# Gated two-branch layer with chunked linear attention, prompt and decode tokens

A Trainium2 kernel in raw Bass, and a series of changes to it. Each change is traced through the code, then its result is given.

The kernel runs 130 weight steps of two units each; Sync loads the units into four `raw` slots, Scalar writes their rounded part to `whi`, Vector writes the remainder to `wlo`, and the tensor engine adds three products per block into PSUM. Vector reads the sums out of the banks, Scalar applies copies, roots and sigmoids, and Pool does squares, gates and masks. In the `S_VA` and `S_ZA` steps the eight decode sequences are handled one at a time: `s0` holds four old states, `s0_hi`, `s0_lo` and `q_x` feed the tensor engine, `new_state` updates the state in place, and `finish` stores it. Counting semaphores such as `units_used`, `lo_ready`, `acc_read`, `old_hi`, `old_lo`, `kv_done` and `oq_done` order the engines, and DMA loads are awaited in multiples of 16.

## The inputs

The reference program's inputs, by name, type and shape:

~~~text
x_prompt: float32 [1, 256, 2048]
x_sample: float32 [8, 8, 2048]
p_prompt: float32 [1, 1, 256, 256]
p_sample: float32 [1, 8, 8, 256]
state_gla: float32 [1, 8, 4, 128, 256]
g_pre: float32 [1, 2048]
w_in: float32 [1, 2048, 10256]
g_v: float32 [1, 1024]
w_s: float32 [1, 4, 128, 128]
b_s: float32 [1, 4, 128]
w_a2: float32 [1, 16, 512]
b_a: float32 [1, 512]
g_o: float32 [1, 4, 256]
w_pa: float32 [1, 1024, 2048]
w_pb: float32 [1, 1024, 2048]
w_o: float32 [1, 2048, 2048]
g_post: float32 [1, 2048]
w_pg: float32 [1, 2048, 2048]
w_pe: float32 [1, 256, 2048]
~~~

## The kernel

This version passes the check below. Parts that the changes do not touch are left out, as marked.

~~~python
from contextlib import ExitStack, contextmanager
import concourse.bass as bass
import numpy as np
from concourse import mybir
F32, F32R, I32 = mybir.dt.float32, mybir.dt.float32r, mybir.dt.int32
ACT = mybir.ActivationFunctionType
ALU = mybir.AluOpType
P = 128
D = 2048
SEQ, CHUNK = 256, 128
DEC_B, DEC_L = 8, 8
DEC = DEC_B * DEC_L
T = SEQ + DEC
EA = EB = D // 2
HA, HB = 4, 4
DV, DK = EB // HB, EB // HB // 2
RANK, TAU, EPS = 16, 16.0, 1e-6
PLE = 256
KX = D // P
KE = EA // P
UK = 8
BLK = 32
NBLK = SEQ // BLK
MID = BLK // 2 - 1
QR = 2 * DEC_L
GRP = 4
S_K = 0
S_Q = S_K + HB
S_V = S_Q + HB
S_ZB = S_V + KE
S_VA = S_ZB + KE
S_ZA = S_VA + KE
S_U = S_ZA + KE
S_GATE = S_U + KE
S_WO = S_GATE + 3 * KX
S_PE = S_WO + KX
S_PG = S_PE + 2
STEPS = S_PG + KX
UNITS = 2 * STEPS
C_GPRE, C_GV, C_GO, C_BA, C_GPOST, C_PARAMS = 0, KX, KX + KE, KX + 2 * KE, KX + 2 * KE + HB, 2 * KX + 2 * KE + HB
C_ID, C_ONE, C_ATT, C_ATS, C_RESET, C_SEL = 0, P, 2 * P, 3 * P, 3 * P + DEC, 3 * P + DEC + T
C_CONSTS = C_SEL + DEC
class Tally:
    def __init__(self, sem, value=0):
        self.sem, self.base, self.k = sem, value, 0
    @property
    def value(self):
        return self.base + self.k
    def up(self, ins):
        ins.then_inc(self.sem, 1)
        self.k += 1
    def next(self, eng, n=1):
        self.k += n
        eng.wait_ge(self.sem, self.value)
@contextmanager
def repeat(eng, n, per):
    starts = {t: t.value for t in per}
    with eng.Fori(0, n) as i:
        for t, by in per.items():
            t.base, t.k = starts[t] + by * i, 0
        yield i
        for t, by in per.items():
            assert t.k == by, (t.sem, t.k, by)
    for t, by in per.items():
        t.base, t.k = starts[t] + by * n, 0
def build(nc, A, O):
    ctx = ExitStack()
    with ctx:
        XC = 8
        XB = KX // XC
        def sem(name):
            return ctx.enter_context(nc.semaphore(name))
        KB = 1024
        start = -(-nc.sbuf_base // 64) * 64
        SMALL = 19 * KB + 256
        total = 188 * KB + SMALL
        ctx.enter_context(nc.sbuf_tensor("arena", [P, (total + start - nc.sbuf_base + 3) // 4 + 1], F32))
        def at(name, off, shape, dtype=F32):
            assert off + int(np.prod(shape[1:])) * 4 <= total, name
            return nc.alloc_sbuf_tensor_at(name, shape, dtype, offset=start + off)
        W0, XG0, M0, Y0, X0, C0 = 0, 48 * KB, 88 * KB, 128 * KB, 168 * KB, 188 * KB
        TB = T * 4
# ... lines 83 to 112 left out
        QW = P - QR
# ... lines 114 to 156 left out
        def col(c, i):
            return par[:, c + i:c + i + 1]
        bank = [ctx.enter_context(nc.psum_tensor(f"bank{b}", [P, 512], F32)) for b in range(8)]
        VT_BANKS = ((6, 7), (2, 3), (6, 7))
        OP_BANKS = ((6, 7), (2, 3))
        PE_BANKS = ((4, 5, 6, 7), (0, 1, 2, 3), (4, 5, 6, 7), (0, 1, 2, 3))
        VAT_BANKS = ((2, 3), (6, 7), (2, 3))
        O_NORM = tuple(S_ZA + 5 + 2 * h for h in range(HB))
        D64, D128, DDEC = NBLK, NBLK + 4, NBLK + 5
        PG_BANKS = (6, 7)
        NORM_BANK = 3
        H_WITH = (0, 2, 5, 9, KX)
# ... lines 169 to 211 left out
        yb_full = sem("yb_full")
        y_full, y_rounded, y_split = sem("y_full"), sem("y_rounded"), sem("y_split")
        m_full, m_rounded, m_split = sem("m_full"), sem("m_rounded"), sem("m_split")
        p_loaded, p_rounded, p_split = sem("p_loaded"), sem("p_rounded"), sem("p_split")
        xr_loaded = [sem(f"xr_loaded{c}") for c in range(4)]
        pe_read = sem("pe_read")
        sum_last, hn_ready = sem("sum_last"), sem("hn_ready")
        h_full, h_rounded, h_split = sem("h_full"), sem("h_rounded"), sem("h_split")
        out_ready, out_stored = sem("out_ready"), sem("out_stored")
        dve_own, act_own, pool_own = sem("dve_own"), sem("act_own"), sem("pool_own")
        block = ctx.enter_context(nc.Block())
        @block.sync
        def _(sp):
            def load_x(c):
                sp.dma_start(x_sb[:, XB * c:XB * c + XB, :], A["x_t"][:, XB * c:XB * c + XB, :])\
                  .then_inc(x_loaded[c], 16)
            def load_unit(q):
                sp.dma_start(raw[:, q], A["w_units"][q]).then_inc(raw_loaded[q], 16)
            for half in range(2):
                for c in range(XC // 2):
                    load_x(XC // 2 * half + c)
                    if half == 0 and c == 0:
                        sp.dma_start(par[:, :], A["params"]).then_inc(par_loaded, 16)
                        sp.dma_start(wr_raw[:], A["w_alr"]).then_inc(alrw_loaded, 16)
                load_unit(2 * half)
                load_unit(2 * half + 1)
            for dst, name in ((con, "consts"), (wst, "w_s_t"), (wsb, "w_s_dec"), (bs, "b_s_rows")):
                sp.dma_start(dst[:], A[name]).then_inc(consts_loaded, 16)
            for n in range(2):
                sp.dma_start(wa2[RANK * n:RANK * n + RANK, :], A["w_a2"]).then_inc(consts_loaded, 16)
            with sp.Fori(1, UNITS // 4) as i:
                for q in range(4):
                    sp.wait_ge(lo_ready, 4 * i + (q - 3))
                    sp.dma_start(raw[:, q], A["w_units"][4 * i + q]).then_inc(raw_loaded[q], 16)
        @block.scalar
        def _(act):
            sig_t, m_full_t, out_t = Tally(sig_done), Tally(m_full), Tally(out_ready)
            def copy_o_prompt(n):
                act.wait_ge(op_done, n + 1)
                for c in range(2):
                    i = 4 * n + 2 * c
                    act.activation(o_sb[:, i:i + 2, 0:SEQ],
                                   bank[OP_BANKS[n][c]][:, :].rearrange("p (i t) -> p i t", i=2), ACT.Copy)\
                       .then_inc(op_copied, 1)
            def split_hi(s, i=None):
                for half in range(2):
                    q = 2 * (s % 2) + half
                    turn = 16 * ((s + 2) // 2 + 1)
                    used = 2 * (s + 2) + half - 3
                    act.wait_ge(raw_loaded[q], turn if i is None else 16 * i + turn)
                    act.wait_ge(units_used, used if i is None else 4 * i + used)
                    act.activation(whi[:, q], raw[:, q], ACT.Copy).then_inc(hi_ready, 1)
            act.wait_ge(att_zeroed, 1)
            act.activation(small["warm"][0:1, 1:2], att1[0:1, 0, 0:1], ACT.Copy).then_inc(tables_loaded, 1)
            act.wait_ge(par_loaded, 16)
            for k in range(KX):
                if k == XB:
                    act.wait_ge(alrw_loaded, 16)
                    act.activation(wr[:, :, 0:RANK], wr_raw[:], ACT.Copy).then_inc(alr_hi, 1)
                if k % XB == 0:
                    act.wait_ge(x_loaded[k // XB], 16)
                act.activation(xhi[:, k, :], x_sb[:, k, :], ACT.Copy, scale=col(C_GPRE, k)).then_inc(x_rounded, 1)
                if k % 8 == 7:
                    for q in (k // 8 * 2, k // 8 * 2 + 1):
                        act.wait_ge(raw_loaded[q], 16)
                        act.activation(whi[:, q], raw[:, q], ACT.Copy).then_inc(hi_ready, 1)
            def root(n, out, x):
                act.wait_ge(var_ready, n)
                act.activation(out, x, ACT.Sqrt).then_inc(r_ready, 1)
            for s in range(S_K, S_V):
                split_hi(s)
                if s == S_K:
                    act.activation(squares[:, 8:16, :], x_sb[:, 8:16, :], ACT.Square).then_inc(squared, 1)
                if s == S_K + 1:
                    root(1, r_tok[:, :], tmp[:, 0, :])
# ... lines 287 to 291 left out
            act.wait_ge(spans_ready, 4)
            act.activation(q_dec[:], cum[:], ACT.Exp, scale=1 / TAU).then_inc(exps_ready, 1)
            act.activation(k_mid[:], q_mid[:], ACT.Exp, scale=-1 / TAU).then_inc(exps_ready, 1)
            act.wait_ge(exps_ready, 2)
# ... lines 296 to 300 left out
            def sigmoid(s):
                act.wait_ge(acc_read, s + 1)
                sig_t.up(act.activation(sig[:, s % 2, :], tmp[:, s % 2, :], ACT.Sigmoid))
            def copy_banks(dst, banks, rows, done):
                for c, b in enumerate(banks):
                    act.activation(dst[:, 512 * c:512 * c + 512], bank[b][0:rows, :], ACT.Copy).then_inc(done, 1)
            for t, s in enumerate(range(S_ZB, S_VA)):
                split_hi(s)
                sigmoid(s)
                if t == 0:
                    act.wait_ge(att_done, 1)
                    act.wait_ge(att_masked, 3)
                    for sub in range(2):
                        r0, r1 = 2 * BLK * sub, 2 * BLK * sub + BLK
                        part = bank[6][:, :].rearrange("p (c h t) -> p c h t", c=2, h=HB)
                        for c, dst in enumerate((att0, att1)):
                            act.activation(dst[r0:r1, :, r1:r1 + BLK], part[r0:r1, c, :, BLK * sub:BLK * sub + BLK],
                                           ACT.Copy).then_inc(att_copied, 1)
                    part = bank[7][:, :].rearrange("p (c h t) -> p c h t", c=2, h=HB)
                    for c, dst in enumerate((att0, att1)):
                        act.activation(dst[0:64, :, 64:P], part[0:64, c, :, :], ACT.Copy).then_inc(att_copied, 1)
                    act.activation(att0[:, :, P:SEQ], bank[2][:, :].rearrange("p (h t) -> p h t", h=HB), ACT.Copy)\
                       .then_inc(att_copied, 1)
                if t == 1:
                    v_new = v_sb[:, :, SEQ:T].rearrange("p i (b t) -> p i b t", t=DEC_L)
                    k_new = k_dec[:, :, SEQ:T].rearrange("p i (b t) -> p i b t", t=DEC_L)
                    for n in (0, 2):
                        act.activation(v_x[:, :, :, n, :].bitcast(F32R), v_new, ACT.Copy).then_inc(x_hi_parts, 1)
                    for n in (0, 1):
                        act.activation(k_x[:, :, :, n, :].bitcast(F32R), k_new, ACT.Copy).then_inc(x_hi_parts, 1)
                    act.wait_ge(kdt_done, 1)
                    copy_banks(kd_t[:].rearrange("p c n -> p (c n)"), (4, 5), P, kdt_copied)
# ... lines 333 to 348 left out
            def root_o(h):
                root(3 + h, r_o[:, h, :], r_o[:, h, :])
            def load_s0(b):
                act.dma_start(s0[:, b % 4], A["s0"][b].rearrange("h d v -> d h v")).then_inc(s0_loaded[b % 4], 16)
            def finish(b):
                act.wait_ge(st_ready, HB * (b + 1))
                act.dma_start(O["st_dec"][b].rearrange("h d v -> d h v"), s0[:, b % 4]).then_inc(s0_stored[b % 4], 16)
            def old_state_hi(b):
                act.wait_ge(s0_loaded[b % 4], 16 * (b // 4 + 1))
                act.wait_ge(q_zeroed, 1)
                if b:
                    act.wait_ge(oq_done, b)
                act.activation(s0_hi[:], s0[:, b % 4], ACT.Copy).then_inc(old_hi, 1)
                q_b = q_dec[:, :, SEQ + DEC_L * b:SEQ + DEC_L * b + DEC_L]
                act.activation(q_x[:, :, QW:QW + DEC_L], q_b, ACT.Copy).then_inc(old_hi, 1)
            for c, s in enumerate(range(S_VA, S_ZA)):
                if c:
                    old_state_hi(c - 1)
                split_hi(s)
                if c == 0:
                    copy_o_prompt(1)
                    for b in range(4):
                        load_s0(b)
                if c >= 2:
                    finish(c - 2)
                if 3 <= c < 7:
                    act.wait_ge(s0_stored[c - 3], 16)
                    load_s0(c + 1)
            for b, s in enumerate(range(S_ZA, S_U)):
                if b == 0:
                    old_state_hi(DEC_B - 1)
                split_hi(s)
                if b == 0:
                    root(2, tmp[:, 2, :], tmp[:, 2, :])
                sigmoid(s)
                if b == 0:
                    finish(6)
                    act.wait_ge(oq_done, DEC_B)
                    copy_banks(oq, (2, 3), P, oq_copied)
                if b == 1:
                    act.wait_ge(o_done, 1)
                    act.activation(o_sb[:, :, SEQ:T], bank[6][:, :].rearrange("p (i t) -> p i t", t=DEC),
                                   ACT.Copy).then_inc(o_copied, 1)
                if b == 1:
                    finish(7)
# ... lines 394 to 407 left out
            for j, s in enumerate(range(S_U, S_GATE)):
                split_hi(s)
                act.wait_ge(y_full, j + 1)
                act.activation(yhi[0][:, j, :], tmp[:, 2 + j % 2, :], ACT.Copy).then_inc(y_rounded, 1)
                act.wait_ge(yb_full, j + 1)
                act.activation(yhi[1][:, j, :], o_sb[:, j, :], ACT.Copy, scale=col(C_GO, j)).then_inc(y_rounded, 1)
                if s in O_NORM:
                    root_o(O_NORM.index(s))
            with repeat(act, KX // 2, {sig_t: 4, m_full_t: 2}) as i:
                for b in range(2):
                    for g in range(3):
                        n = 3 * b + g
                        for half in range(2):
# ... lines 421 to 424 left out
                            act.wait_ge(units_used, 12 * i + used)
                            act.activation(whi[:, q], raw[:, q], ACT.Copy).then_inc(hi_ready, 1)
                        if g < 2:
                            act.wait_ge(acc_read, 6 * i + (S_GATE + n + 1))
                            sig_t.up(act.activation(sig[:, g, :], tmp[:, g, :], ACT.Sigmoid))
                        else:
                            m_full_t.next(act)
                            act.activation(mhi[:, 2 * i + b, :], tmp[:, 2, :], ACT.Copy).then_inc(m_rounded, 1)
            act.wait_ge(units_used, 2 * S_WO)
            act.dma_start(p_raw[:], A["p_t"]).then_inc(p_loaded, 16)
# ... lines 435 to 438 left out
            act.wait_ge(p_loaded, 16)
            act.activation(p_hi[:], p_raw[:], ACT.Copy).then_inc(p_rounded, 1)
            with repeat(act, KX // 2 - 1, {}) as i:
                for b in range(2):
# ... lines 443 to 455 left out
            def last_gate(s, b, i=None, used=None, at_=None):
                used = used or 2 * s + 2
                if s >= S_PG + 2:
                    n = S_PE + s - S_PG - 1
                    act.wait_ge(acc_read, n if i is None else 2 * i + n)
                act.wait_ge(units_used, used if i is None else 4 * i + used)
                sig_t.up(act.activation(sig[:, b, :], bank[at_ or b][:, 0:T], ACT.Sigmoid))
            def store(j):
                out_t.next(act)
                act.dma_start(O["y"][:, j, :], pe_out[:, j, :]).then_inc(out_stored, 16)
# ... lines 466 to 481 left out
        def _(dve):
# ... lines 483 to 488 left out
            def then(ins):
                own.up(ins)
                dve.wait_ge(dve_own, own.value)
            def low(q, ready, used):
                dve.wait_ge(hi_ready, ready)
                dve.wait_ge(units_used, used)
                dve.tensor_tensor(wlo[:, q], raw[:, q], whi[:, q].bitcast(F32), ALU.subtract).then_inc(lo_ready, 1)
            def split_lo(s, i=None):
                for half in range(2):
                    u = 2 * (s + 2) + half
                    low(2 * (s % 2) + half, *((u + 1, u - 3) if i is None else (4 * i + (u + 1), 4 * i + (u - 3))))
            def sums(s, i=None, by=4):
                dve.wait_ge(units_used, 2 * s + 2 if i is None else by * i + (2 * s + 2))
            def variance(out, src, n):
                then(dve.tensor_scalar(out, src, 1.0 / n, EPS, ALU.mult, ALU.add))
                dve.reciprocal(out, out).then_inc(var_ready, 1)
# ... lines 505 to 570 left out
            dve.tensor_tensor(decays[:, :, D128:D128 + 1], decays[:, :, D64 + 2:D64 + 3],
                              decays[:, :, D64 + 3:D64 + 4], ALU.mult).then_inc(decays_kept, 1)
            dve.tensor_copy(decays[:, :, DDEC:DDEC + DEC_B], ends_d).then_inc(decays_kept, 1)
            with repeat(dve, KE // 2, {acc_t: 2}) as i:
                for b in range(2):
# ... lines 576 to 578 left out
            def gate_input(s, n):
                sums(s)
                if n >= 2:
                    dve.wait_ge(gate_ready, n - 1)
                acc_t.up(dve.tensor_tensor(tmp[:, s % 2, :], bank[s % 2][:, 0:T], r, ALU.mult))
            for t, s in enumerate(range(S_ZB, S_VA)):
                split_lo(s)
                gate_input(s, t)
                if t == 0:
                    dve.wait_ge(att_zeroed, 3)
                    dve.wait_ge(att_done, 1)
                    mask = con[:, C_ATT:C_ATT + P].bitcast(I32)
                    for c, dst in enumerate((att0, att1)):
# ... lines 592 to 608 left out
            def variance_o(h):
                dve.wait_ge(sum_done, 3)
                variance(r_o[:, h, :], bank[4 + h][:, 0:T], DV)
            def new_state(b):
                dve.wait_ge(kv_done, b + 1)
                dve.wait_ge(old_lo, 2 * b + 2)
                for h in range(HB):
                    kv = bank[4 + h // 2][:, DV * (h % 2):DV * (h % 2) + DV]
                    st_t.up(dve.scalar_tensor_tensor(s0[:, b % 4, h, :], s0[:, b % 4, h, :],
                                                     decays[:, h, DDEC + b:DDEC + b + 1], kv, ALU.mult, ALU.add))
            def old_state_lo(b):
                dve.wait_ge(old_hi, 2 * b + 2)
                dve.tensor_tensor(s0_lo[:], s0[:, b % 4], s0_hi[:].bitcast(F32), ALU.subtract).then_inc(old_lo, 1)
                dve.tensor_tensor(q_x[:, :, QW + DEC_L:P], q_dec[:, :, SEQ + DEC_L * b:SEQ + DEC_L * b + DEC_L],
                                  q_x[:, :, QW:QW + DEC_L].bitcast(F32), ALU.subtract).then_inc(old_lo, 1)
            for c, s in enumerate(range(S_VA, S_ZA)):
                if c:
                    old_state_lo(c - 1)
                split_lo(s)
                sums(s)
                acc_t.up(dve.tensor_tensor(va_sb[:, c, :], bank[s % 2][:, 0:T], r, ALU.mult))
                if c:
                    new_state(c - 1)
            for b, s in enumerate(range(S_ZA, S_U)):
                if b == 0:
                    old_state_lo(DEC_B - 1)
                split_lo(s)
                if b == 0:
                    dve.wait_ge(sum_done, 2)
                    variance(tmp[:, 2, :], bank[7][:, 0:T], EA)
                gate_input(s, KE + b)
                if b == 0:
                    new_state(DEC_B - 1)
                if s in O_NORM:
# ... lines 643 to 648 left out
                if b >= 4:
# ... lines 650 to 652 left out
                    for c in range(2):
                        i = 2 * (b - 4) + c
                        h = i // 2
                        dve.tensor_tensor(sp_sb[:, i, 0:SEQ].rearrange("p (c t) -> p c t", t=CHUNK),
                                          bank[2 + c][:, 0:SEQ].rearrange("p (c t) -> p c t", t=CHUNK),
                                          bs[:, h:h + 1, :].to_broadcast([P, 2, CHUNK]), ALU.add).then_inc(sp_read, 1)
                        dve.tensor_tensor(sp_sb[:, i, SEQ:T].rearrange("p (c t) -> p c t", t=DEC_L),
                                          bank[2 + c][:, SEQ:T].rearrange("p (c t) -> p c t", t=DEC_L),
                                          bs[:, h:h + 1, 0:DEC_L].to_broadcast([P, DEC_B, DEC_L]), ALU.add)\
                           .then_inc(sp_read, 1)
            def y_low(j):
                dve.wait_ge(y_rounded, 2 * j + 1)
                dve.tensor_tensor(ylo[0][:, j, :], tmp[:, 2 + j % 2, :], yhi[0][:, j, :].bitcast(F32), ALU.subtract)\
                   .then_inc(y_split, 1)
                dve.wait_ge(y_rounded, 2 * j + 2)
                dve.scalar_tensor_tensor(ylo[1][:, j, :], o_sb[:, j, :], col(C_GO, j), yhi[1][:, j, :].bitcast(F32),
                                         ALU.mult, ALU.subtract).then_inc(y_split, 1)
            dve.wait_ge(gate_ready, 2 * KE)
            for j, s in enumerate(range(S_U, S_GATE)):
# ... lines 672 to 675 left out
                if j >= 2:
                    dve.wait_ge(y_full, j - 1)
                acc_t.up(dve.tensor_tensor(tmp[:, j % 2, :], bank[s % 2][:, 0:T], r, ALU.mult))
                dve.wait_ge(branch_gated, j + 1)
                if j >= 2:
                    dve.wait_ge(y_split, 2 * j - 2)
                dve.wait_ge(acc_read, acc_t.value)
                dve.tensor_tensor(tmp[:, 2 + j % 2, :], tmp[:, j % 2, :], za_gate[:, j, :], ALU.mult)\
                   .then_inc(y_full, 1)
                if j:
                    y_low(j - 1)
            y_low(KE - 1)
            dve.wait_ge(y_full, KE)
            dve.wait_ge(y_split, 2 * KE)
            with repeat(dve, KX // 2, {acc_t: 6, sig_t: 4, own: 2, m_full_t: 2, m_round_t: 2}) as i:
# ... lines 691 to 708 left out
            def wo_sums(s, i=None, j=None):
                u = 2 * (s + 2)
                q = 2 * (s % 2)
                low(q, *((u + 1, u - 3) if i is None else (4 * i + (u + 1), 4 * i + (u - 3))))
                sums(s, i)
                acc_t.up(dve.tensor_copy(mo_sb[:, j, :], bank[s % 2][:, 0:T]))
                if s != S_WO + KX - 1:
                    low(q + 1, *((u + 2, u - 2) if i is None else (4 * i + (u + 2), 4 * i + (u - 2))))
# ... lines 717 to 724 left out
                wo_sums(S_WO + KX - 2 + b, None, KX - 2 + b)
            dve.wait_ge(acc_read, acc_t.value)
            dve.tensor_tensor(tmp[:, 0, :], mo_sb[:, KX - 1, :], mo_sb[:, KX - 1, :], ALU.mult).then_inc(sum_last, 1)
            low(3, 2 * S_PE + 4, 2 * S_PE)
            dve.wait_ge(sum_done, 4)
            variance(r_tok[:, :], bank[NORM_BANK][:, 0:T], D)
            AHEAD = 5
            def h_norm(k):
                dve.scalar_tensor_tensor(mo_sb[:, k, :], mo_sb[:, k, :], col(C_GPOST, k), r, ALU.mult, ALU.mult)\
                   .then_inc(hn_ready, 1)
            for n in range(4):
                if n == 0:
                    dve.wait_ge(r_ready, 3 + HB)
                    dve.wait_ge(sum_last, 1)
                    for k in range(AHEAD):
                        h_norm(k)
                low(n, 2 * S_PG + n + 1, 2 * S_PE + n + 1)
                for k in range(H_WITH[n], H_WITH[n + 1]):
                    if k + AHEAD < KX:
                        h_norm(k + AHEAD)
                    dve.wait_ge(h_rounded, k + 1)
                    dve.tensor_tensor(mlo[:, k, :], h_sb[:, k, :], mhi[:, k, :].bitcast(F32), ALU.subtract)\
                       .then_inc(h_split, 1)
            def output(j, b):
                sig_t.next(dve)
                acc_t.up(dve.tensor_tensor(tmp[:, b, :], sig[:, b, :], pe_out[:, j, :], ALU.mult))
                dve.wait_ge(acc_read, acc_t.value)
                out_t.up(dve.tensor_tensor(pe_out[:, j, :], tmp[:, b, :], h_sb[:, j, :], ALU.add))
                dve.wait_ge(out_ready, out_t.value)
# ... lines 754 to 762 left out
        @block.gpsimd
        def _(pool):
            own = Tally(pool_own)
            def then(ins):
                own.up(ins)
                pool.wait_ge(pool_own, own.value)
            for x in (att1, att0, att_s):
                pool.memset(x[:], 0.0).then_inc(att_zeroed, 1)
            for c in range(2):
                if c == 0:
                    for n in range(XC // 2):
                        pool.wait_ge(x_loaded[n], 16)
                    then(pool.tensor_tensor(squares[:, 0:8, :], x_sb[:, 0:8, :], x_sb[:, 0:8, :], ALU.mult))
                else:
                    pool.wait_ge(squared, 1)
                for w in (4, 2):
                    a = 8 * c
                    then(pool.tensor_tensor(squares[:, a:a + w, :], squares[:, a:a + w, :],
                                            squares[:, a + w:a + 2 * w, :], ALU.add))
            pool.tensor_tensor(squares[:, 0:2, :], squares[:, 0:2, :], squares[:, 8:10, :], ALU.add)\
                .then_inc(sq_ready, 1)
            pool.wait_ge(consts_loaded, 16 * 6)
            for w, n in ((wst, CHUNK), (wsb, DEC)):
                pool.affine_select(out=w[:], in_=w[:], compare_op=ALU.is_ge, fill=0.0, base=0,
                                   pattern=[[0, HA], [1, n]], channel_multiplier=-1).then_inc(ws_masked, 1)
            pool.wait_ge(acc_read, S_V)
            pool.wait_ge(decays_kept, 2)
# ... lines 790 to 792 left out
            blk_q = q_dec[:, :, 0:SEQ].rearrange("p h (c t) -> p h c t", t=BLK)
            def decayed(out, x, d0, d1=None, step=1, positions=BLK):
                if d0 is None:
                    return pool.tensor_copy(out, x)
                n = 1 if d1 is None else len(range(d0, d1, step))
                by = decays[:, :, d0:(d0 + 1 if d1 is None else d1):step]
                if n == 1:
                    return pool.tensor_tensor(out, x, by.to_broadcast([P, HB, positions]), ALU.mult)
                by = by.rearrange("p h (c o) -> p h c o", o=1).to_broadcast([P, HB, n, positions])
                return pool.tensor_tensor(out, x, by, ALU.mult)
# ... lines 803 to 817 left out
            def add_squares(x, first, last):
                if first:
                    then(pool.tensor_tensor(v_sum[:, :], x, x, ALU.mult))
                else:
                    then(pool.tensor_tensor(v_sq[:, :], x, x, ALU.mult))
                    add = pool.tensor_tensor(v_sum[:, :], v_sum[:, :], v_sq[:, :], ALU.add)
                    if last:
                        add.then_inc(sq_ready, 1)
                    else:
                        then(add)
            def gate(n, out):
                pool.wait_ge(sig_done, n + 1)
                pool.tensor_tensor(out, tmp[:, n % 2, :], sig[:, n % 2, :], ALU.mult).then_inc(gate_ready, 1)
            for t in range(KE):
                gate(t, zb_gate[:, t, :])
                if t == 0:
                    pool.wait_ge(att_done, 1)
                    pool.memset(q_x[:].bitcast(F32), 0.0).then_inc(q_zeroed, 1)
            for c in range(KE):
                pool.wait_ge(acc_read, S_VA + c + 1)
                add_squares(va_sb[:, c, :], c == 0, c == KE - 1)
            for b in range(KE):
                gate(KE + b, za_gate[:, b, :])
                if b == 1:
                    pool.wait_ge(o_copied, 1)
                    pool.wait_ge(st_stored, 16)
                if 1 <= b <= 2:
                    for h in (2 * b - 2, 2 * b - 1):
                        o_h = o_sb[:, 2 * h:2 * h + 2, :]
                        then(pool.tensor_tensor(o_sq[:, h], o_h, o_h, ALU.mult))
                        add = pool.tensor_tensor(o_sum[:, h, :], o_sq[:, h, 0, :], o_sq[:, h, 1, :], ALU.add)
                        add.then_inc(o_squared, 1)
                if b >= 4:
                    pool.wait_ge(sp_read, 4 * (b - 3))
# ... lines 852 to 866 left out
            then(pool.tensor_tensor(sig[:, 1, :], mo_sb[:, KX - 2, :], mo_sb[:, KX - 2, :], ALU.mult))
            pool.tensor_tensor(sig[:, 0, :], sig[:, 0, :], sig[:, 1, :], ALU.add).then_inc(sq_ready, 1)
            for k in range(KX):
                if k % 4 == 0:
                    pool.wait_ge(xr_loaded[k // 4], 16)
                pool.wait_ge(hn_ready, k + 1)
                pool.tensor_tensor(h_sb[:, k, :], h_sb[:, k, :], mo_sb[:, k, :], ALU.add).then_inc(h_full, 1)
        @block.tensor
        def _(pe):
            def product(acc, q, hi, lo, k0, first, last, used=True, wait_k=None):
                for k in range(UK):
                    if wait_k is not None:
                        pe.wait_ge(wait_k, k0 + k + 1)
                    h, l = whi[:, q, k, :], wlo[:, q, k, :]
                    pe.matmul(acc, h, hi[:, k0 + k, :], start=first and k == 0, stop=False)
                    pe.matmul(acc, h, lo[:, k0 + k, :], start=False, stop=False)
                    m = pe.matmul(acc, l, hi[:, k0 + k, :], start=False, stop=last and k == UK - 1)
                m.then_inc(units_used, 1)
            def ready(u, i=None, by=4):
                pe.wait_ge(lo_ready, u + 1 if i is None else by * i + (u + 1))
            def step(s, hi, lo, i=None, by=2, free=None, wait_k=None, acc=None):
                if free is not False:
                    n = s - 1 if free is None else free
                    pe.wait_ge(acc_read, n if i is None else by * i + n)
                acc = acc or bank[s % 2]
                for half in range(2):
                    ready(2 * s + half, i, 2 * by)
                    product(acc[:, 0:T], 2 * (s % 2) + half, hi, lo, UK * half, half == 0, half == 1,
                            wait_k=wait_k)
            def sum_partitions(acc, x):
                return pe.matmul(acc, ones, x, start=True, stop=True)
            def three(acc, h, l, hi, lo, first, last):
                pe.matmul(acc, h, hi, start=first, stop=False)
                pe.matmul(acc, h, lo, start=False, stop=False)
                return pe.matmul(acc, l, hi, start=False, stop=last)
# ... lines 902 to 930 left out
            def to_tokens(x, t, banks, done):
                w = P if t < 2 else DEC
                for i in range(KE):
                    m = pe.transpose(bank[banks[i // 4]][0:w, P * (i % 4):P * (i % 4) + P],
                                     x[:, i, P * t:P * t + w], ident)
                m.then_inc(done, 1)
            def stack_rows(x, n, banks):
                for g in range(2):
                    for i in range(n):
                        c = n * g + i
                        m = pe.transpose(bank[banks[c // 4]][:, P * (c % 4):P * (c % 4) + P],
                                         x[:, i, GRP * g:GRP * g + GRP].rearrange("p b n t -> p (b n t)"), ident)
                m.then_inc(xt_done, 1)
            def o_prompt(n):
                for c in range(4):
                    i = 4 * n + c
                    acc = bank[OP_BANKS[n][c // 2]][:, SEQ * (c % 2):SEQ * (c % 2) + SEQ]
                    v0, v1 = (v_t[:, t, P * i:P * i + P] for t in range(2))
                    pe.matmul(acc[:, 0:P], v0, att0[:, i // 2, 0:P], start=True, stop=True)
                    pe.matmul(acc[:, P:SEQ], v0, att0[:, i // 2, P:SEQ], start=True, stop=False)
                    m = pe.matmul(acc[:, P:SEQ], v1, att1[:, i // 2, :], start=False, stop=True)
                m.then_inc(op_done, 1)
            for t, s in enumerate(range(S_ZB, S_VA)):
                step(s, xhi, xlo)
                if t == 0:
# ... lines 956 to 970 left out
                    for h in range(HB):
                        m = pe.matmul(bank[2][:, P * h:P * h + P], k_128[:, h, :], q_128[:, h, :],
                                      start=True, stop=True)
                    m.then_inc(att_done, 1)
                if t == 1:
                    pe.wait_ge(att_masked, 3)
# ... lines 977 to 1001 left out
            def sequence(b):
                rows = slice(BLK * (b % GRP), BLK * (b % GRP) + BLK)
                for h in range(HB):
                    m = pe.matmul(bank[4 + h // 2][:, DV * (h % 2):DV * (h % 2) + DV],
                                  kx_t[rows, b // GRP, DK * h:DK * h + DK], vx_t[rows, b // GRP, DV * h:DV * h + DV],
                                  start=True, stop=True)
                m.then_inc(kv_done, 1)
                pe.wait_ge(old_lo, 2 * b + 2)
                for h in range(HB):
                    q_b = q_x[:, h, QW - QR * b:QW - QR * b + P]
                    acc = bank[2 + h // 2][:, DV * (h % 2):DV * (h % 2) + DV]
                    pe.matmul(acc, q_b, s0_hi[:, h, :], start=b == 0 and h % 2 == 0, stop=False, skip_group_check=True)
                    m = pe.matmul(acc, q_b, s0_lo[:, h, :], start=False, stop=b == DEC_B - 1, skip_group_check=True)
                m.then_inc(oq_done, 1)
            for c, s in enumerate(range(S_VA, S_ZA)):
                step(s, xhi, xlo)
                if c == 0:
                    pe.wait_ge(xt_copied, 6)
                    pe.wait_ge(op_copied, 2)
                    o_prompt(1)
                    for i in range(KE):
                        pe.matmul(bank[6][:, DEC * i:DEC * i + DEC], v_ts[:, P * i:P * i + P], att_s[:, i // 2, :],
                                  start=i == 0, stop=False, skip_group_check=True)
                else:
                    if c == 1:
                        pe.wait_ge(ps_copied, 2)
                        pe.wait_ge(op_copied, 4)
                    else:
                        pe.wait_ge(st_ready, HB * (c - 1))
                    sequence(c - 1)
            for b, s in enumerate(range(S_ZA, S_U)):
                step(s, xhi, xlo)
                if b == 0:
                    pe.wait_ge(sq_ready, 2)
                    sum_partitions(bank[7][:, 0:T], v_sum[:, :]).then_inc(sum_done, 1)
                    pe.wait_ge(st_ready, HB * (DEC_B - 1))
                    sequence(DEC_B - 1)
                if b == 1:
                    pe.wait_ge(oq_copied, 2)
                    for i in range(KE):
                        m = pe.matmul(bank[6][:, DEC * i:DEC * i + DEC], oq[:, P * i:P * i + P],
                                      con[:, C_SEL:C_SEL + DEC], start=False, stop=True, skip_group_check=True)
                    m.then_inc(o_done, 1)
                if b == 4:
                    pe.wait_ge(o_squared, HB)
                    pe.wait_ge(vat_copied, 4)
                    for h in range(HB):
                        m = sum_partitions(bank[4 + h][:, 0:T], o_sum[:, h, :])
                    m.then_inc(sum_done, 1)
# ... lines 1051 to 1075 left out
            with repeat(pe, KX // 2, {}) as i:
                for b in range(2):
# ... lines 1078 to 1082 left out
                    for half in range(2):
                        ready(2 * s + half, i, 12)
                        product(bank[2 + half][:, 0:T], 2 * (s % 2) + half, yhi[half], ylo[half], 0, True, True)
            step(S_WO, mhi, mlo, wait_k=m_split)
            step(S_WO + 1, mhi, mlo)
            with repeat(pe, KX // 2 - 1, {}) as i:
# ... lines 1089 to 1091 left out
            for n in range(4):
                if n == 1:
                    pe.wait_ge(acc_read, S_PE)
                if n >= 2:
                    pe.wait_ge(pe_read, 4 * (n - 1))
                ready(2 * S_PE + n)
                for c in range(4):
                    if n == 0 and c == 2:
                        pe.wait_ge(sq_ready, 3)
                        pe.matmul(bank[NORM_BANK][:, 0:T], ones, sig[:, 0, :], start=True, stop=False)
                        pe.wait_ge(sum_last, 1)
                        pe.matmul(bank[NORM_BANK][:, 0:T], ones, tmp[:, 0, :], start=False, stop=True)\
                          .then_inc(sum_done, 1)
# ... lines 1105 to 1111 left out
            for half in range(2):
                ready(2 * S_PG + 2 * half + 1)
                for k in range(UK):
                    n = UK * half + k
                    pe.wait_ge(h_split, n + 1)
                    for b in range(2):
                        m = three(bank[PG_BANKS[b]][:, 0:T], whi[:, 2 * half + b, k, :], wlo[:, 2 * half + b, k, :],
                                  mhi[:, n, :], mlo[:, n, :], n == 0, n == KX - 1)
                        if k == UK - 1:
                            m.then_inc(units_used, 1)
            pe.wait_ge(pe_read, 16)
            for b in range(2):
                step(S_PG + 2 + b, mhi, mlo, free=False)
            with repeat(pe, KX // 2 - 2, {}) as i:
                for b in range(2):
                    step(S_PG + 4 + b, mhi, mlo, i, free=S_PE + 3 + b)
def columns():
    sizes = (EA, EA, EA, HB * DK, HB * DK, EB, EB, RANK, D, D)
    u, va, za, q, k, vb, zb, lr, ma, mb = np.cumsum((0,) + sizes[:-1]).tolist()
    blocks = ((k, HB), (q, HB), (vb, KE), (zb, KE), (va, KE), (za, KE), (u, KE))
    order = [s + P * i for s, n in blocks for i in range(n)]
    return order, lr, ma, mb
def constants():
    c = np.zeros((P, C_CONSTS), np.float32)
    c[:, C_ID:C_ID + P] = np.eye(P)
    c[:, C_ONE:C_ONE + P] = 1
    s, t = np.mgrid[0:P, 0:P]
    c[:, C_ATT:C_ATT + P] = (s // BLK == t // BLK) & (t >= s)
    s, t = np.mgrid[0:DEC, 0:DEC]
    c[:DEC, C_ATS:C_ATS + DEC] = (s // DEC_L == t // DEC_L) & (t >= s)
    rows = np.arange(P)
    c[rows, C_SEL + rows // QR * DEC_L + rows % DEC_L] = 1
    c[:, C_RESET:C_RESET + T] = 1
    c[:, C_RESET:C_RESET + SEQ:BLK] = 0
    c[:, C_RESET + SEQ:C_RESET + T:DEC_L] = 0
    return c
def kernel(**inputs):
    import concourse.bacc as _bacc
# ... lines 1150 to 1152 left out
    def tokens_last(prompt, sample):
        x = np.concatenate([prompt.reshape(SEQ, -1), sample.reshape(DEC, -1)])
        return np.ascontiguousarray(x.reshape(T, -1, P).transpose(2, 1, 0))
# ... lines 1156 to 1158 left out
    at = [0]
    def add(w, c):
        for k in range(0, w.shape[0], UK * P):
            units[at[0]] = w[k:k + UK * P, c:c + P].reshape(UK, P, P).transpose(1, 0, 2)
            at[0] += 1
# ... lines 1164 to 1201 left out
    A = {n: nc.dram_tensor(f"in_{n}", v.shape, F32, kind="ExternalInput").ap() for n, v in arrays.items()}
    O = {n: nc.dram_tensor(f"out_{n}", s, F32, kind="ExternalOutput").ap() for n, s in outs.items()}
# ... lines 1204 to 1214 left out
~~~

## The check

Each version is built for the chip and then run in the instruction-level simulator with its race detector on. The run must end, and the outputs must be finite and agree with the reference within bounds. A version can fail by a data race (a PSUM bank conflict among them), a semaphore race, a deadlock, NaN or inf, wrong values, a read of memory that it has not written, or a refusal by the build. The simulator fills memory that was never written with NaN and refuses most reads of bytes that still belong to an earlier tile.

## Change 1, to the kernel above

~~~diff
--- before.py
+++ after.py
@@ -838,11 +838,11 @@
                 add_squares(va_sb[:, c, :], c == 0, c == KE - 1)
             for b in range(KE):
                 gate(KE + b, za_gate[:, b, :])
-                if b == 1:
+                if b == 0:
                     pool.wait_ge(o_copied, 1)
                     pool.wait_ge(st_stored, 16)
-                if 1 <= b <= 2:
-                    for h in (2 * b - 2, 2 * b - 1):
+                if b < 2:
+                    for h in (2 * b, 2 * b + 1):
                         o_h = o_sb[:, 2 * h:2 * h + 2, :]
                         then(pool.tensor_tensor(o_sq[:, h], o_h, o_h, ALU.mult))
                         add = pool.tensor_tensor(o_sum[:, h, :], o_sq[:, h, 0, :], o_sq[:, h, 1, :], ALU.add)
@@ -1006,13 +1006,14 @@
                                   kx_t[rows, b // GRP, DK * h:DK * h + DK], vx_t[rows, b // GRP, DV * h:DV * h + DV],
                                   start=True, stop=True)
                 m.then_inc(kv_done, 1)
-                pe.wait_ge(old_lo, 2 * b + 2)
-                for h in range(HB):
-                    q_b = q_x[:, h, QW - QR * b:QW - QR * b + P]
-                    acc = bank[2 + h // 2][:, DV * (h % 2):DV * (h % 2) + DV]
-                    pe.matmul(acc, q_b, s0_hi[:, h, :], start=b == 0 and h % 2 == 0, stop=False, skip_group_check=True)
-                    m = pe.matmul(acc, q_b, s0_lo[:, h, :], start=False, stop=b == DEC_B - 1, skip_group_check=True)
-                m.then_inc(oq_done, 1)
+                pe.wait_ge(s0_loaded[b % 4], 16 * (b // 4 + 1))
+                for i in range(KE):
+                    h, half = i // 2, i % 2
+                    c0 = DEC * i + DEC_L * b
+                    m = pe.matmul(bank[6][:, c0:c0 + DEC_L], s0[:, b % 4, h, P * half:P * half + P],
+                                  q_dec[:, h, SEQ + DEC_L * b:SEQ + DEC_L * b + DEC_L], start=False,
+                                  stop=True, skip_group_check=True)
+                m.then_inc(o_done, 1)
             for c, s in enumerate(range(S_VA, S_ZA)):
                 step(s, xhi, xlo)
                 if c == 0:
@@ -1025,7 +1026,6 @@
                 else:
                     if c == 1:
                         pe.wait_ge(ps_copied, 2)
-                        pe.wait_ge(op_copied, 4)
                     else:
                         pe.wait_ge(st_ready, HB * (c - 1))
                     sequence(c - 1)
~~~

This change has `sequence` multiply the old states in `s0` by `q_dec` straight into `bank[6]`, signalling `o_done` instead of `oq_done`, drops an `op_copied` wait, and moves the Pool squares of `o_sb` one iteration earlier. Two things are to be checked: whether every remaining wait on `oq_done` is still met, and whether the matmuls finish reading `s0[:, b % 4]` before `new_state(b)` overwrites it.

`old_state_hi` still holds `act.wait_ge(oq_done, b)` under `if b:`, and Scalar later has `act.wait_ge(oq_done, DEC_B)`. In `sequence` the diff replaces `m.then_inc(oq_done, 1)` by `m.then_inc(o_done, 1)`, so its eight calls no longer supply the counts 1 to 8. That is a fault, but b = 0 skips the wait; Scalar meets it in `old_state_hi(1)`, at c = 2.

At c = 1, `sequence(0)` issues four matmuls into banks 4 and 5, the last with `m.then_inc(kv_done, 1)`, and only then the eight matmuls that read `s0[:, b % 4, h, P * half:P * half + P]`. Vector's `new_state(0)` writes `s0[:, b % 4, h, :]` after `dve.wait_ge(kv_done, b + 1)` and `dve.wait_ge(old_lo, 2 * b + 2)`. The first is met by a matmul that precedes all eight readers. The second is met by Vector's own `old_state_lo(0)`. The last reader raises `o_done`, which `new_state` does not await.

So Vector may overwrite slot 0 of `s0` while the tensor engine still reads the old state: a data race, one pass before Scalar stalls.

Verdict: it fails with a data race.

Result: the version failed with a data race.

~~~text
RaceCondition: Single-core race (core 0)
WRITE(state_dec_99) without proper synchronization with prior op READ(state_dec_99) which is PE instruction #1419, but this WRITE is only synchronized with PE instructions through #1418.
Prior Instruction I-3649 :  PE Matmult wait:S[s0_loaded0]>=16 out=[dt.float32@bank6_set:[[512, 128], [1, 8]]] in=[dt.float32@q_dec_68_set+256:[[1280, 128], [1, 8]], dt.float32@state_dec_99_set:[[4096, 128], [1, 128]]] start_tensor_calc=False stop_tensor_calc=True tile_size=(128, 128) tile_position=(0, 0) 
[cut]
~~~

## Change 2, to the kernel above

~~~diff
--- before.py
+++ after.py
@@ -215,8 +215,7 @@
         p_loaded, p_rounded, p_split = sem("p_loaded"), sem("p_rounded"), sem("p_split")
         xr_loaded = [sem(f"xr_loaded{c}") for c in range(4)]
         pe_read = sem("pe_read")
-        sum_last, hn_ready = sem("sum_last"), sem("hn_ready")
-        h_full, h_rounded, h_split = sem("h_full"), sem("h_rounded"), sem("h_split")
+        sum_last, hn_ready, h_full, h_rounded, h_split = sem("sum_last"), sem("hn_ready"), sem("h_full"), sem("h_rounded"), sem("h_split")
         out_ready, out_stored = sem("out_ready"), sem("out_stored")
         dve_own, act_own, pool_own = sem("dve_own"), sem("act_own"), sem("pool_own")
         block = ctx.enter_context(nc.Block())
@@ -359,12 +358,12 @@
                 if b:
                     act.wait_ge(oq_done, b)
                 act.activation(s0_hi[:], s0[:, b % 4], ACT.Copy).then_inc(old_hi, 1)
-                q_b = q_dec[:, :, SEQ + DEC_L * b:SEQ + DEC_L * b + DEC_L]
-                act.activation(q_x[:, :, QW:QW + DEC_L], q_b, ACT.Copy).then_inc(old_hi, 1)
+                act.activation(q_x[:, :, QW:QW + DEC_L], q_dec[:, :, SEQ + DEC_L * b:SEQ + DEC_L * b + DEC_L], ACT.Copy)\
+                   .then_inc(old_hi, 1)
             for c, s in enumerate(range(S_VA, S_ZA)):
+                split_hi(s)
                 if c:
                     old_state_hi(c - 1)
-                split_hi(s)
                 if c == 0:
                     copy_o_prompt(1)
                     for b in range(4):
@@ -375,10 +374,9 @@
                     act.wait_ge(s0_stored[c - 3], 16)
                     load_s0(c + 1)
             for b, s in enumerate(range(S_ZA, S_U)):
+                split_hi(s)
                 if b == 0:
                     old_state_hi(DEC_B - 1)
-                split_hi(s)
-                if b == 0:
                     root(2, tmp[:, 2, :], tmp[:, 2, :])
                 sigmoid(s)
                 if b == 0:
@@ -622,18 +620,17 @@
                 dve.tensor_tensor(q_x[:, :, QW + DEC_L:P], q_dec[:, :, SEQ + DEC_L * b:SEQ + DEC_L * b + DEC_L],
                                   q_x[:, :, QW:QW + DEC_L].bitcast(F32), ALU.subtract).then_inc(old_lo, 1)
             for c, s in enumerate(range(S_VA, S_ZA)):
+                split_lo(s)
                 if c:
                     old_state_lo(c - 1)
-                split_lo(s)
                 sums(s)
                 acc_t.up(dve.tensor_tensor(va_sb[:, c, :], bank[s % 2][:, 0:T], r, ALU.mult))
                 if c:
                     new_state(c - 1)
             for b, s in enumerate(range(S_ZA, S_U)):
+                split_lo(s)
                 if b == 0:
                     old_state_lo(DEC_B - 1)
-                split_lo(s)
-                if b == 0:
                     dve.wait_ge(sum_done, 2)
                     variance(tmp[:, 2, :], bank[7][:, 0:T], EA)
                 gate_input(s, KE + b)
@@ -680,8 +677,7 @@
                 if j >= 2:
                     dve.wait_ge(y_split, 2 * j - 2)
                 dve.wait_ge(acc_read, acc_t.value)
-                dve.tensor_tensor(tmp[:, 2 + j % 2, :], tmp[:, j % 2, :], za_gate[:, j, :], ALU.mult)\
-                   .then_inc(y_full, 1)
+                dve.tensor_tensor(tmp[:, 2 + j % 2, :], tmp[:, j % 2, :], za_gate[:, j, :], ALU.mult).then_inc(y_full, 1)
                 if j:
                     y_low(j - 1)
             y_low(KE - 1)
@@ -779,8 +775,7 @@
                     a = 8 * c
                     then(pool.tensor_tensor(squares[:, a:a + w, :], squares[:, a:a + w, :],
                                             squares[:, a + w:a + 2 * w, :], ALU.add))
-            pool.tensor_tensor(squares[:, 0:2, :], squares[:, 0:2, :], squares[:, 8:10, :], ALU.add)\
-                .then_inc(sq_ready, 1)
+            pool.tensor_tensor(squares[:, 0:2, :], squares[:, 0:2, :], squares[:, 8:10, :], ALU.add).then_inc(sq_ready, 1)
             pool.wait_ge(consts_loaded, 16 * 6)
             for w, n in ((wst, CHUNK), (wsb, DEC)):
                 pool.affine_select(out=w[:], in_=w[:], compare_op=ALU.is_ge, fill=0.0, base=0,
@@ -1128,8 +1123,7 @@
 def columns():
     sizes = (EA, EA, EA, HB * DK, HB * DK, EB, EB, RANK, D, D)
     u, va, za, q, k, vb, zb, lr, ma, mb = np.cumsum((0,) + sizes[:-1]).tolist()
-    blocks = ((k, HB), (q, HB), (vb, KE), (zb, KE), (va, KE), (za, KE), (u, KE))
-    order = [s + P * i for s, n in blocks for i in range(n)]
+    order = [s + P * i for s, n in ((k, HB), (q, HB), (vb, KE), (zb, KE), (va, KE), (za, KE), (u, KE)) for i in range(n)]
     return order, lr, ma, mb
 def constants():
     c = np.zeros((P, C_CONSTS), np.float32)
~~~

This change puts `split_hi` ahead of `old_state_hi` and `split_lo` ahead of `old_state_lo` in the `S_VA` and `S_ZA` loops, and otherwise only reformats lines. Two things are to be checked: whether the `units_used` counts that `split_hi(s)` awaits are reached without `sequence(c - 1)`, and whether `s0_hi` and `q_x` are still rewritten only after `oq_done` shows their last matmuls finished.

In `split_hi(s)`, `used = 2 * (s + 2) + half - 3` gives 2s + 1 and 2s + 2, and each `product` adds one to `units_used`, so `step(s)` supplies both. For c = 1, s = 25, these are 51 and 52. On the tensor engine `step(s, xhi, xlo)` stands before `sequence(c - 1)`. It needs `lo_ready` 2s + 2, from `split_lo(s - 2)`, and `acc_read` s - 1. Ahead of it stands `sequence(c - 2)`, whose `old_lo` count came in the previous pass. `split_lo(s)` awaits `hi_ready` 2s + 6 from `split_hi(s)`. At s = 32 the counts are 65 and 66, again before `sequence(DEC_B - 1)`. No circle arises.

In `old_state_hi(b)`, `act.wait_ge(oq_done, b)` precedes both activations. Count b is raised by the last matmul of `sequence(b - 1)`, and the Trainium skill's TensorE page states that matmuls complete in program order, so every read of `s0_hi`, `s0_lo` and `q_x` is over. Vector writes `s0_lo` and its `q_x` columns after `old_hi` 2b + 2, raised behind that wait. For b = 0 there is no earlier reader.

Verdict: it passes the check.

Result: the version passed the check.

## Change 3, on top of change 2

~~~diff
--- before.py
+++ after.py
@@ -274,6 +274,11 @@
                     for q in (k // 8 * 2, k // 8 * 2 + 1):
                         act.wait_ge(raw_loaded[q], 16)
                         act.activation(whi[:, q], raw[:, q], ACT.Copy).then_inc(hi_ready, 1)
+                    if k == 7:
+                        for dst, name in ((con, "consts"), (wst, "w_s_t"), (wsb, "w_s_dec"), (bs, "b_s_rows")):
+                            act.dma_start(dst[:], A[name]).then_inc(consts_loaded, 16)
+                        for n in range(2):
+                            act.dma_start(wa2[RANK * n:RANK * n + RANK, :], A["w_a2"]).then_inc(consts_loaded, 16)
             def root(n, out, x):
                 act.wait_ge(var_ready, n)
                 act.activation(out, x, ACT.Sqrt).then_inc(r_ready, 1)
@@ -352,18 +357,8 @@
             def finish(b):
                 act.wait_ge(st_ready, HB * (b + 1))
                 act.dma_start(O["st_dec"][b].rearrange("h d v -> d h v"), s0[:, b % 4]).then_inc(s0_stored[b % 4], 16)
-            def old_state_hi(b):
-                act.wait_ge(s0_loaded[b % 4], 16 * (b // 4 + 1))
-                act.wait_ge(q_zeroed, 1)
-                if b:
-                    act.wait_ge(oq_done, b)
-                act.activation(s0_hi[:], s0[:, b % 4], ACT.Copy).then_inc(old_hi, 1)
-                act.activation(q_x[:, :, QW:QW + DEC_L], q_dec[:, :, SEQ + DEC_L * b:SEQ + DEC_L * b + DEC_L], ACT.Copy)\
-                   .then_inc(old_hi, 1)
             for c, s in enumerate(range(S_VA, S_ZA)):
                 split_hi(s)
-                if c:
-                    old_state_hi(c - 1)
                 if c == 0:
                     copy_o_prompt(1)
                     for b in range(4):
@@ -376,7 +371,6 @@
             for b, s in enumerate(range(S_ZA, S_U)):
                 split_hi(s)
                 if b == 0:
-                    old_state_hi(DEC_B - 1)
                     root(2, tmp[:, 2, :], tmp[:, 2, :])
                 sigmoid(s)
                 if b == 0:
~~~

This change adds the six constant loads to the Scalar queue after `k == 7`, leaving those on the Sync queue, and removes `old_state_hi` with its calls. Two things are to be checked: whether `consts_loaded` at `16 * 6` still means that `wst` and `wsb` receive no later write from a load, and whether the `old_hi` counts that `old_state_lo` awaits are still reached.

Sync issues six loads with `.then_inc(consts_loaded, 16)`, and Scalar now issues the same six after k = 7, so the total is 192. Up to there Scalar has waited on `att_zeroed`, `par_loaded`, `alrw_loaded`, `x_loaded[0]` to `x_loaded[3]`, `raw_loaded[0]` and `raw_loaded[1]`. None of these counts a constant load, and Sync waits on nothing before its own six. The Trainium skill's DMA page says only an awaited completion semaphore orders two DMAs. The first pair therefore writes `con` twice, unordered.

Both copies of `con` carry the same bytes, so that pair alone would not harm a chip. For `wst` and `wsb` the harm is real: `pool.wait_ge(consts_loaded, 16 * 6)` can be met by any mix of the twelve, and a load landing after `affine_select` restores the masked entries.

`old_state_lo(b)` awaits `old_hi` 2b + 2, and the diff deletes both increments in `old_state_hi`. Vector would stop in `old_state_lo(0)`, at s = 25. The loads stand in Scalar's opening k loop, far ahead of that, so the unordered writes of `con` are met first.

Verdict: it fails with a data race.

Result: the version failed with a data race.

~~~text
RaceCondition: Single-core race (core 0)
WRITE(consts_114) without proper synchronization with prior op WRITE(consts_114) that updates consts_loaded to 16, but this WRITE only waited on consts_loaded >= 0. Both are SDMA packets (numbered per (queue, engine) ring, over the whole run, in the order their producers registered them): prior is packets on HWDGE queue of SP (qSPDynamicHW) engines 0,1,2,3,4,5,6,7,8,9,10,11,12,13,14,15 (#14 on engine 0); current is packets on HWDGE queue of Activation (qActDynamicHW) engines 0,1,2,3,4,5,6,7,8,9,10,11,12,13,14,15 (#0 on engine 0): different DMA queues, and nothing but a waited semaphore orders  [cut]
[cut]
~~~
